# A change to a kernel

A Trainium2 kernel in raw Bass. Each change is traced through the code before it is run; then its result is given, and at the end why.

## The inputs

From the reference program:

~~~python
D_MODEL = 1024
BATCH = 1
SEQ = 512
DEPTH = 1
CTX_LEN = 256
GRID_W = 64
EXPAND = 2
D_INNER = EXPAND * D_MODEL
D_FOURIER = D_INNER // 4
FOURIER_GROUP = 64
N_FOURIER_GROUPS = D_FOURIER // FOURIER_GROUP
D_SSD = D_INNER - D_FOURIER
SSD_HEAD_DIM = 64
N_SSD_HEADS = D_SSD // SSD_HEAD_DIM
N_BC_GROUPS = 4
HEADS_PER_GROUP = N_SSD_HEADS // N_BC_GROUPS
D_STATE = 128
CONV_K = 3
CONV_CH = D_SSD + 2 * N_BC_GROUPS * D_STATE
CHUNK = 128
D_PROJ = 2 * D_FOURIER + D_SSD + CONV_CH + 2 * N_SSD_HEADS
PROJ_SPLITS = (D_FOURIER, 2 * D_FOURIER, 2 * D_FOURIER + D_SSD, 2 * D_FOURIER + D_SSD + CONV_CH)
EPS = 1e-6
DEPTH_2 = 2
HEAD_DIM = 64
HG_HEADS = 4
HG_WIDTH = HG_HEADS * HEAD_DIM
HG_CHUNK = 64
ATT_HEADS = 8
ATT_KV_HEADS = 2
ATT_WIDTH = ATT_HEADS * HEAD_DIM
ATT_KV_WIDTH = ATT_KV_HEADS * HEAD_DIM
WINDOW = 128
ROPE_THETA = 10000.0
SG_GROUPS = 4
SG_WIDTH = SG_GROUPS * HEAD_DIM
SG_CHUNK = 128
MIX_WIDTH = HG_WIDTH + ATT_WIDTH + SG_WIDTH
D_FF = 2816
N_NORMS = 8
def setup_inputs(seed=0):
    out = dict(first_inputs(seed))
    for name, value in second_inputs(seed + 1).items():
        if name != "x":
            out[name + "_2"] = value
    return out
def setup_inputs(seed=0):
    import zlib
    import numpy as np
    out = dict(_drawn_inputs(seed))
    spreads = {}
    factors = {'ctx': 8.0,
     'c_ctx': 8.0,
     'conv_b': 4.689,
     'd_skip': 4.04,
     'ssd_norm_w': 2.971,
     'b_fourier': 24.215,
     'attn_sinks_2': 8.0,
     'sg_ln_gain_2': 3.16,
     'hgrn_norm_gain_2': 3.584}
    for name, (base, spread) in spreads.items():
        noise = np.random.default_rng([zlib.crc32(name.encode()), seed]).standard_normal(out[name].shape)
        drawn = base * np.exp(spread * noise) if base else spread * noise
        out[name] = __import__('jax').numpy.asarray(drawn.astype(out[name].dtype))
    for name, factor in factors.items():
        out[name] = (out[name] * factor).astype(out[name].dtype)
    return out
~~~

## The kernel

This version passes the check below. Parts that the changes do not touch are left out, as marked.

~~~python
from contextlib import ExitStack
import numpy as np
import concourse.bass as bass
from concourse import mybir
F32 = mybir.dt.float32
F32R = mybir.dt.float32r
I32 = mybir.dt.int32
U8 = mybir.dt.uint8
ALU = mybir.AluOpType
ACT = mybir.ActivationFunctionType
AX = mybir.AxisListType
P = 128
SEQ = 512
# ... lines 14 to 26 left out
DEPTH = 2
# ... lines 28 to 37 left out
HEADS = 24
# ... lines 39 to 44 left out
DT_ROWS = 2 * HEADS
# ... lines 46 to 67 left out
    bank, earlier, last, ring = [], [], {}, 0
# ... lines 69 to 92 left out
    def done(self, name, *keys, bank_of=None):
        s = self.sem(name)
        self.n[name] += 1
        for key in keys:
            assert (name, key) not in self.values, (name, key)
            self.values[name, key] = self.n[name]
        if bank_of is not None:
            self.freed[bank_of] = (name, self.n[name])
        return s, 1
    def after(self, name, key):
        if self.counted is None:
            return self.sem(name), 1
        return self.sem(name), self.counted[0][name, key]
    def bank_free(self, tile):
        if self.counted is None:
            return None
        name, value = self.counted[1][tile]
        return self.sem(name), value
LEVELS = [1, 2, 4, 8, 16, 32, 64]
C_ID, C_ONE, C_BLK, C_ROT, C_TRI, C_BELOW = range(0, 6 * P, P)
# ... lines 113 to 119 stand in the diff
    table[:, C_ID:C_ID + P] = p == f
    table[:, C_ONE:C_ONE + P] = 1.0
    table[:, C_BLK:C_BLK + P] = p // 64 == f // 64
    table[:, C_ROT:C_ROT + P] = (p == f - 32) * (f % 64 >= 32) * 1.0 - (p == f + 32) * (f % 64 < 32) * 1.0
    table[:, C_TRI:C_TRI + P] = p <= f
    table[:, C_BELOW:C_BELOW + P] = f < p
    j = np.arange(2 * P)[None, :]
# ... lines 127 to 132 stand in the diff
        levels[:, n + 1] = (p // (2 * b) == f // (2 * b)) & (p % (2 * b) < b) & (f % (2 * b) >= b)
    t, c = np.arange(SEQ), np.arange(64)
    full = 2 * np.pi * np.outer(t, t) / SEQ
    part = 2 * np.pi * np.outer(c, c) / 64
    norm = 1.0 / np.sqrt(SEQ * 64.0)
# ... lines 138 to 144 left out
    return table, levels.reshape(P, -1), dft_c, np.ascontiguousarray(dft_t.reshape(P, -1))
# ... lines 146 to 151 left out
def build(nc, a, out, counted, stages):
# ... lines 153 to 155 left out
    with ctx:
        ev = Events(nc, ctx, counted)
        done, after, bank_free = ev.done, ev.after, ev.bank_free
        base = -(-nc.sbuf_base // 32) * 32
        def at(name, offset, shape, dt=F32):
            return nc.alloc_sbuf_tensor_at(name, [P, *shape], dt, offset=base + offset)
        def loads(*names):
            return {n: ctx.enter_context(nc.semaphore(f"loaded_{n}")) for n in names}
        KB = 1024
# ... lines 165 to 170 left out
        h = at("h", 80 * KB, [KT, SEQ])
        CONST = 96 * KB
        DYN = CONST + 15 * KB
        table = at("table", CONST, [C_COLS])
        masks = at("masks", CONST + 5 * KB, [len(LEVELS) + 1, P], U8)
# ... lines 176 to 181 stand in the diff
        small = at("small", CONST + 6 * KB + 704, [80])
        cos_t = at("cos_t", CONST + 7 * KB, [SEQ])
        sin_t = at("sin_t", CONST + 9 * KB, [SEQ])
        inv_rms = at("inv_rms", CONST + 11 * KB, [SEQ])
        sq_sum = at("sq_sum", CONST + 13 * KB, [SEQ])
# ... lines 187 to 231 left out
        cum = at("cum", CONST + 7 * KB, [SEQ + CTX])
        dft_c = at("dft_c", CONST + 10 * KB, [2 * P])
        tot_diag = at("tot_diag", CONST + 11 * KB, [4, DT_ROWS])
# ... lines 235 to 245 left out
        pos = at("pos", DYN + 86 * KB, [SEQ])
        angle, turns = at("angle", DYN + 64 * KB, [SEQ]), at("turns", DYN + 66 * KB, [SEQ])
        cbt = [at("cbt0", 94 * KB, [4, P]), at("cbt1", 44 * KB, [4, P])]
        x_dec = at("x_dec", DYN + 76 * KB, [2, GC])
# ... lines 250 to 256 stand in the diff
        mix_lo2 = at("mix_lo2", DYN + 16 * KB, [MIX_T - KT, SEQ], F32R)
        par1 = at("par1", SM, [P1_COLS])
        mod = at("mod", SM + 1216, [ADA_T, 2])
        in_scale = at("in_scale", SM + 1408, [KT, 2])
        x_weight = at("x_weight", SM + 1472, [4, 2, HEADS])
        y_decay = at("y_decay", SM + 4 * P1_CONV, [4, 2, HEADS])
        ctx_w_tok = at("ctx_w_tok", SM + 2240, [2, DT_ROWS])
# ... lines 264 to 276 left out
        ident = table[:, C_ID:C_ID + P]
        ones = table[:, C_ONE:C_ONE + P]
        blk64 = table[:, C_BLK:C_BLK + P]
        rot = table[:, C_ROT:C_ROT + P]
        banks = ctx.enter_context(nc.psum_tensor("banks", [P, 8, SEQ], F32))
        bank = [banks[:, i] for i in range(8)]
# ... lines 283 to 292 left out
        ld = loads("par1", "ctx", "dft_c", "dft_t", "x_again", "table", "masks", "par2", "pos", "h", *[f"mix{i}" for i in range(DEPTH)],
# ... lines 294 to 323 left out
        def _(pool):
            unit_high = ev.sem("unit_high")
            split = [WHOLE_UNITS]
            def low_part(i):
                for s in (slice(n, n + 2) for n in range(0, UNIT, 2)):
                    piece = pool.tensor_tensor(wlo[:, i, s], raw[:, i, s], whi[:, i, s].bitcast(F32), ALU.subtract)
# ... lines 330 to 336 left out
            def own_terms(g):
                pool.wait_ge(*after("cb_diag", ("x_own", g)))
                pool.tensor_tensor(y_tok[g][:, :, :].rearrange("p i (h f) -> p i h f", f=64),
                                   x_tok[:, :, g * GC:(g + 1) * GC].rearrange("p i (h f) -> p i h f", f=64),
                                   dt_tok[:, :, 6 * g:6 * g + 6].unsqueeze(3).broadcast_to([P, 4, 6, 64]), ALU.mult)\
                    .then_inc(*done("y_own", g))
            def add_part(g, c):
# ... lines 344 to 346 left out
                pool.tensor_tensor(y, y, y_part[:, :, :], ALU.add).then_inc(*done("y_tok", (g, c)))
# ... lines 348 to 397 left out
        def _(act):
# ... lines 399 to 422 left out
            def inverse_halves(key):
                for e in range(2):
                    dst = inv_rms[:, e * HALF:e * HALF + HALF]
                    act.wait_ge(*after("summed", (key, e)))
                    act.activation(dst, bank[4 + e][:, 0:HALF], ACT.Ln, scale=1.0 / D, bias=eps).then_inc(*done("log", (key, e)))
# ... lines 428 to 451 left out
            def inverse_root(*sums):
                for key, n, src, dst in sums:
                    act.wait_ge(*after("summed", key))
                    act.activation(dst, src, ACT.Ln, scale=1.0 / n, bias=eps).then_inc(*done("log", key))
# ... lines 456 to 559 left out
            def first_block_act():
                act.dma_start(par1[:, :], a["par1"]).then_inc(ld["par1"], 16)
                load_tables()
                act.dma_start(h[:, :, :], a["x"].rearrange("p (k t) -> p k t", t=SEQ)).then_inc(ld["h"], 16)
                act.dma_start(ctx_raw[:, :, :], a["ctx"].rearrange("p (k t) -> p k t", t=CTX)).then_inc(ld["ctx"], 16)
                act.dma_start(dft_c[:, :], a["dft_c"]).then_inc(ld["dft_c"], 16)
                act.wait_ge(ld["par1"], 16)
# ... lines 567 to 584 left out
                for u in range(ADA_UNITS):
# ... lines 586 to 588 left out
                    elif u == 6:
                        act.wait_ge(ld["h"], 16)
# ... lines 591 to 594 left out
                    elif u == 9:
                        act.wait_ge(ld["ctx"], 16)
# ... lines 597 to 605 left out
                for k in range(KT):
# ... lines 607 to 610 left out
                    act.activation(x_scaled[:, k], x_scaled[:, k], ACT.Identity, bias=mod[:, k, 0:1], scale=in_scale[:, k, 0:1])\
# ... lines 612 to 618 left out
                for m in range(IN1A_T):
# ... lines 620 to 625 left out
                    if m == DT0:
                        act.activation(dt_raw[:, 0:SEQ], acc[acc_of[t]][:], ACT.Identity, bias=par1[:, P1_DTB:P1_DTB + 1])\
                            .then_inc(*done("dt_raw", 0, bank_of=t))
                        act.activation(dt_raw[:, SEQ:], ctx_bank[0][:, 0:CTX], ACT.Identity,
                                       bias=par1[:, P1_DTB:P1_DTB + 1]).then_inc(*done("dt_raw", 1))
# ... lines 631 to 638 left out
                    if m == U0:
                        act.wait_ge(*after("conv_out", C0 + 3))
                        act.dma_start(dft_t[:, :, :], a["dft_t"].rearrange("p (i t) -> p i t", t=SEQ)).then_inc(ld["dft_t"], 16)
                    if m == U0 + 1:
                        step_sizes_start()
                    if m in (ZF0 + 2, ZF0 + 3):
                        wave_sines(m - ZF0 - 2)
                step_sizes()
                wave_high(0)
                wave_high(1)
# ... lines 649 to 664 stand in the diff
                        high_parts(units_at("in1b", 3 * g + j // 2) + 2)
                    if g < GROUPS and j == 0:
                        if g >= 2:
                            act.wait_ge(*after("ssd_m", 6 * (g - 1) - 1))
                        act.wait_ge(*after("cb", g))
                        act.activation(cbt[g % 2][:, :, :], bank[2].rearrange("p (i f) -> p i f", f=P), ACT.Copy)\
                            .then_inc(*done("cbt", g))
                        if g == 0:
                            act.wait_ge(*after("cb", ("decay_rows", 0)))
                            rows = bank[3][:, 0:4 * DT_ROWS].rearrange("p (i r) -> p i r", r=DT_ROWS)
                            act.activation(chunk_decay[:, :, 0], rows[:, 0:3, 0:HEADS], ACT.Copy)
                            act.activation(chunk_decay[:, :, 1], rows[:, 3:0:-1, HEADS:], ACT.Copy)\
                                .then_inc(*done("dt_act", ("chunk_decay", 0)))
                    if g < GROUPS and j % 2:
                        m = 3 * g + j // 2
                        t = first_tile["in1b"] + m
                        act.wait_ge(*after("product", ("in1b", m)))
# ... lines 682 to 687 stand in the diff
                        mix1_high_part(2 * (v - 18))
                        mix1_high_part(2 * (v - 18) + 1)
                    if -1 <= v < HEADS - 1:
                        head(v + 1)
                    if v in SUM_SLOTS:
# ... lines 693 to 704 left out
                act.dma_start(h[:, :, :], a["x"].rearrange("p (k t) -> p k t", t=SEQ)).then_inc(ld["x_again"], 16)
# ... lines 706 to 713 left out
            def conv_out(m):
# ... lines 715 to 717 left out
                if m >= C0:
                    act.activation(c_x[:, n], buf[:, 0:SEQ], ACT.Silu, bias=b).then_inc(*done("conv_out", m))
                elif m < XS0:
                    act.activation(b_x[:, n], buf[:, 0:SEQ], ACT.Silu, bias=b)
                    act.activation(buf[:, SEQ:], buf[:, SEQ:], ACT.Silu, bias=b).then_inc(*done("conv_out", m))
                else:
                    act.activation(buf[:, :], buf[:, :], ACT.Silu, bias=b).then_inc(*done("conv_out", m))
# ... lines 725 to 736 left out
            def step_sizes_start():
                act.wait_ge(*after("dt_raw", 1))
                act.activation(dt[1][:, :], dt_raw[:, :], ACT.Abs).then_inc(*done("dt_act", "abs"))
                act.wait_ge(*after("dt_act", "abs"))
                act.activation(dt_small[:, 0:1], par1[:, P1_DTB + 1:P1_DTB + 2], ACT.Exp)
                act.activation(dt[1][:, :], dt[1][:, :], ACT.Exp, scale=-1.0).then_inc(*done("dt_act", "exp"))
            def step_sizes():
                log_and_exp()
                act.wait_ge(*after("dt_step", ("dt_cum", 0)))
                act.activation(dt_small[:, 4:8], dt_small[:, 4:8], ACT.Exp)
                act.activation(dt[2][:, :], dt[2][:, :], ACT.Exp).then_inc(*done("dt_act", "weight"))
                act.wait_ge(*after("dt_act", "weight"))
                act.activation(dt[3][:, 0:SEQ], dt[1][:, 0:SEQ], ACT.Ln).then_inc(*done("dt_act", "ln"))
                act.activation(cum_rows[:], cum[:, 0:SEQ], ACT.Copy).then_inc(*done("dt_act", "cum"))
                act.activation(dt_raw[:, 0:SEQ], cum[:, 0:SEQ], ACT.Exp).then_inc(*done("dt_act", "decay"))
# ... lines 752 to 780 left out
            def token_steps():
# ... lines 782 to 784 left out
                act.activation(ctx_w_tok[:, :, :], bank[1][:, 4 * 64:6 * 64].rearrange("p (i r) -> p i r", r=64)[:, :, 0:DT_ROWS],
                               ACT.Copy).then_inc(*done("dt_act", ("ctx_w_tok", 0)))
# ... lines 787 to 790 left out
                act.activation(dt_tok[:, :, :], bank[2][:, 4 * 64:].rearrange("p (i r) -> p i r", r=64)[:, :, HEADS:DT_ROWS],
                               ACT.Copy).then_inc(*done("dt_act", ("dt_tok", 0)))
            eps = small[:, 0:1]
            def load_tables():
                act.dma_start(table[:, :], a["table"]).then_inc(ld["table"], 16)
                act.dma_start(masks_f[:, :, :], a["masks"].rearrange("p (l f) -> p l f", f=P)).then_inc(ld["masks"], 16)
                act.dma_start(par2[:, :, :], a["par2"].rearrange("l p c -> p l c")).then_inc(ld["par2"], 16)
# ... lines 798 to 805 left out
            for layer in range(DEPTH):
                for s in range(4):
                    q = (layer, s)
                    if s == 3:
                        act.dma_start(ple_raw[:, :, :], a["ple"][layer].rearrange("p (k t) -> p k t", t=SEQ))\
                            .then_inc(ld[f"ple{layer}"], 16)
# ... lines 812 to 826 left out
                    elif s == 1:
                        act.dma_start(mixpar[:, :], a["mixpar"][layer]).then_inc(ld[f"mix{layer}"], 16)
# ... lines 829 to 856 left out
                    else:
                        for m in range(KT):
                            tile_ready(("gate", layer), m, KT)
                            if m == 3:
                                act.wait_ge(ld[f"ple{layer}"], 16)
# ... lines 862 to 874 left out
        def _(v):
# ... lines 876 to 930 left out
            def hgrn_cumulate(layer):
# ... lines 932 to 935 left out
                for g in range(2):
                    for n in range(4):
                        c = slice(n * P, (n + 1) * P)
                        v.tensor_tensor_scan(gate_b[:, g, c], diff[:, g, c], diff[:, g, c], 0.0,
                                             ALU.add, ALU.bypass).then_inc(*done("hg_cum", (layer, g, n)))
# ... lines 941 to 1015 left out
            def attention(layer):
                def rotate(i):
# ... lines 1018 to 1025 left out
                    v.tensor_tensor(zi, tmp[0][:], tmp[1][:], ALU.add).then_inc(*done("att_roped", (layer, i)))
                def shifts(i):
# ... lines 1028 to 1039 left out
                    v.tensor_tensor(st[:, 2], st[:, 1], sink, ALU.subtract).then_inc(*done("att_shift", (layer, i)))
                def probabilities(i):
                    st = stat[i % 3]
                    v.wait_ge(*after("att_exp", (layer, i)))
                    v.tensor_tensor(st[:, 5], st[:, 3], st[:, 4], ALU.add).then_inc(*done("att_probs", ("att_den", (layer, i))))
# ... lines 1045 to 1059 left out
            def gating_center(layer):
                v.wait_ge(*after("sg_pe", ("ln_mean", layer)))
                v.scalar_tensor_tensor(z[:, 10:12], acc[2][:].unsqueeze(1).broadcast_to([P, 2, SEQ]), -1.0 / (2 * P),
                                       z[:, 10:12], ALU.mult, ALU.add).then_inc(*done("sg_step", ("ln_x", layer)))
            def gating_scale(layer):
                v.wait_ge(ld[f"mix{layer}"], 16)
# ... lines 1066 to 1072 left out
            def gating_out(layer):
                for g in range(2):
                    v.wait_ge(*after("sg_pe", ("sg_mixed", (layer, g))))
                    bias = mixpar[:, M2_SGB + g * P:M2_SGB + (g + 1) * P].unsqueeze(1).broadcast_to([P, 4, P])
# ... lines 1077 to 1082 left out
            def prepare():
                ready = lambda key: v.wait_ge(*after("prepared", key))
                v.wait_ge(ld["masks"], 16)
                v.tensor_copy(masks[:, :, :], masks_f[:, :, :]).then_inc(*done("masks", 0))
                v.wait_ge(ld["table"], 16)
                v.tensor_copy(below[:], table[:, C_BELOW:C_BELOW + P])
                v.wait_ge(ld["par2"], 16)
# ... lines 1090 to 1098 left out
                v.tensor_tensor(small[:, 4:6], small[:, 8:10], small[:, 10:12], ALU.add).then_inc(*done("prepared", "lsum"))
# ... lines 1100 to 1102 left out
                v.tensor_tensor(small[:, 8:12].rearrange("p (l g) -> p l g", l=2), small[:, 8:12].rearrange("p (l g) -> p l g", l=2),
                                small[:, 6:8].unsqueeze(1).broadcast_to([P, 2, 2]), ALU.mult).then_inc(*done("prepared", "probs"))
                ready("probs")
                v.tensor_tensor(small[:, 12:14], small[:, 8:10], small[:, 8:10], ALU.subtract)
                v.tensor_tensor(small[:, 16:18], small[:, 8:10], small[:, 10:12], ALU.add).then_inc(*done("prepared", "psum"))
                ready("psum")
                v.tensor_tensor(small[:, 14:16], small[:, 16:18], small[:, 8:10], ALU.subtract).then_inc(*done("prepared", "lb"))
# ... lines 1110 to 1117 left out
            def prepare_angles():
                ready = lambda key: v.wait_ge(*after("prepared", key))
                v.wait_ge(ld["table"], 16)
                v.wait_ge(ld["pos"], 16)
                v.tensor_copy(turns[:], pos[:].bitcast(I32)).then_inc(*done("prepared", "pos"))
                ready("pos")
                v.tensor_scalar(angle[:], turns[:], table[:, C_INV:C_INV + 1], None, ALU.mult)\
# ... lines 1125 to 1130 left out
                for name, dst, turn in (("cos", cos_t, 0.25), ("sin", sin_t, 0.0)):
                    v.tensor_scalar(turns[:], angle[:], 1 / two_pi, turn, ALU.mult, ALU.add)\
                        .then_inc(*done("prepared", (name, 0)))
                    ready((name, 0))
                    v.tensor_scalar(turns[:], turns[:], 12582912.0, None, ALU.add).then_inc(*done("prepared", (name, 1)))
                    ready((name, 1))
                    v.tensor_scalar(turns[:], turns[:], -12582912.0, None, ALU.add).then_inc(*done("prepared", (name, 2)))
                    ready((name, 2))
                    src = angle
                    for n, c in enumerate((c1, c2, c3)):
                        v.scalar_tensor_tensor(dst[:], turns[:], -c, src[:], ALU.mult, ALU.add)\
# ... lines 1142 to 1144 left out
                    v.tensor_scalar(dst[:], dst[:], turn * two_pi, 3.1415925, ALU.add, ALU.min)\
# ... lines 1146 to 1149 left out
            def first_block_dve():
                v.wait_ge(*after("c_silu", "high"))
                v.tensor_tensor(c_parts[:, :, 2:4], c_silu[:, :, :], c_parts[:, :, 0:2].bitcast(F32), ALU.subtract)\
                    .then_inc(*done("start_step", ("c_low", 0)))
                def ada_low(u):
# ... lines 1155 to 1157 left out
                    v.tensor_tensor(ada_lo[:, u % ADA_SPLIT], ada_raw[u % ADA_SLOTS][:, :, :], ada_hi[:, u % ADA_SPLIT].bitcast(F32),
                                    ALU.subtract).then_inc(*done("ada_low", u))
                for u in range(ADA_UNITS):
                    ada_low(u)
                    if u == 2:
                        v.wait_ge(ld["table"], 16)
                        v.tensor_tensor(join[0:4], ident[0:4, 0:2], ident[0:4, 2:4], ALU.add).then_inc(*done("start_step", ("c_low", "join")))
                        prepare()
                    elif u in (14, 15):
# ... lines 1167 to 1169 left out
                        v.tensor_tensor(x_scaled[:, s], h[:, s], inv_rms[:].unsqueeze(1).broadcast_to([P, 4, SEQ]), ALU.mult)\
                            .then_inc(*done("start_step", ("x_normed", u - 14)))
                v.tensor_tensor(ctx_scaled[:, :, :], ctx_raw[:, :, :], sq_sum[:, 0:CTX].unsqueeze(1).broadcast_to([P, KT, CTX]),
                                ALU.mult).then_inc(*done("start_step", ("x_normed", "ctx")))
                v.wait_ge(*after("mod_turned", 0))
                v.tensor_tensor(mod[:, 0:2 * KT], bank[TURNED][:, 0:4 * KT].rearrange("p (m c) -> p m c", c=2),
                                par1[:, P1_ADA:P1_ADA + 2 * KT].unsqueeze(2).broadcast_to([P, 2 * KT, 2]), ALU.add)\
                    .then_inc(*done("start_step", ("mod", 0)))
                v.wait_ge(*after("start_step", ("mod", 0)))
                v.scalar_tensor_tensor(in_scale[:, :, :], mod[:, KT:2 * KT], 1.0,
                                       par1[:, P1_NORM:P1_NORM + KT].unsqueeze(2).broadcast_to([P, KT, 2]),
                                       ALU.add, ALU.mult).then_inc(*done("start_step", ("in_scale", 0)))
# ... lines 1182 to 1184 left out
                def in_low(k):
                    for c, (src, hi, lo) in enumerate(((x_scaled, xhi, xlo), (ctx_scaled, ctx_hi, ctx_lo))):
                        v.wait_ge(*after("in_high", (k, c)))
                        v.tensor_tensor(lo[:, k], src[:, k], hi[:, k].bitcast(F32), ALU.subtract).then_inc(*done("in_low", (k, c)))
                for k in range(KT):
                    v.tensor_scalar(ctx_scaled[:, k], ctx_scaled[:, k], in_scale[:, k, 1:2], mod[:, k, 1:2], ALU.mult, ALU.add)\
# ... lines 1191 to 1194 left out
                for m in range(B0, U0):
                    if m == B0 + 2:
                        v.wait_ge(*after("mod_turned", 1))
                        v.tensor_tensor(mod[:, 2 * KT:], bank[6][:, 0:2 * KT].rearrange("p (m c) -> p m c", c=2),
                                        par1[:, P1_ADA + 2 * KT:P1_ADA + ADA_T].unsqueeze(2).broadcast_to([P, KT, 2]), ALU.add)\
                            .then_inc(*done("start_step", ("mod", 1)))
                    convolve(m)
                step_sizes()
                wave_form(0)
                wave_form(1)
                wave_low(0)
# ... lines 1206 to 1214 stand in the diff
                for n in range(2 * GROUPS):
                    g, d = divmod(n, 2)
                    if n >= 2:
                        v.wait_ge(*after("state", n - 2))
                    v.tensor_tensor(ctx_weighted[n % 2][:, :, :].rearrange("p i (h f) -> p i h f", f=64),
                                    ctx_tok[:, :, g * GC:(g + 1) * GC].rearrange("p i (h f) -> p i h f", f=64),
                                    ctx_w_tok[:, :, d * HEADS + 6 * g:d * HEADS + 6 * g + 6].unsqueeze(3)
                                    .broadcast_to([P, 2, 6, 64]), ALU.mult).then_inc(*done("ctx_weighted", n))
                for m in range(FT4):
                    t = first_tile["four"] + m
# ... lines 1225 to 1230 stand in the diff
                    if s >= 2 and s % 2 == 0:
                        gate_tile(s // 2 - 1)
                    if g < GROUPS and j == 0:
                        own_scale(g)
# ... lines 1235 to 1249 left out
                v.wait_ge(ld["x_again"], 16)
                for m in range(KT):
                    t = first_tile["out1"] + m
                    v.wait_ge(*after("product", ("out1", m)))
                    v.scalar_tensor_tensor(h[:, m], acc[acc_of[t]][:], mod[:, 2 * KT + m, 0:1], h[:, m], ALU.mult, ALU.add)\
# ... lines 1255 to 1260 left out
            def convolve(m):
# ... lines 1262 to 1271 left out
                for tap in (0, 1, 2, 3, 5, 6, 7, 8):
# ... lines 1273 to 1276 left out
                    v.scalar_tensor_tensor(dst[:, ys, xs_], src[:, yi, xi], w[:, tap:tap + 1], dst[:, ys, xs_],
                                           ALU.mult, ALU.add)\
# ... lines 1279 to 1281 left out
                if m < C0:
# ... lines 1283 to 1285 left out
                    v.scalar_tensor_tensor(dst[:, 1:], src[:, 0:CTX - 1], w[:, 3:4], dst[:, 1:], ALU.mult, ALU.add)\
                        .then_inc(*done("conv_tap", (m, "l")))
                    v.wait_ge(*after("conv_tap", (m, "l")))
                    v.scalar_tensor_tensor(dst[:, 0:CTX - 1], src[:, 1:], w[:, 5:6], dst[:, 0:CTX - 1], ALU.mult, ALU.add)\
                        .then_inc(*done("conv", m))
            def step_sizes():
                n = [0]
                def link(ins, *keys):
                    n[0] += 1
                    ins.then_inc(*done("dt_step", n[0], *keys))
                    v.wait_ge(*after("dt_step", n[0]))
                e, q, z2 = dt[1], dt[2], dt[3]
                v.wait_ge(*after("dt_act", "exp"))
                v.tensor_scalar(dt_small[:, 1:2], dt_small[:, 0:1], -1.0, None, ALU.mult)
                link(v.tensor_scalar(q[:], e[:], 2.0, None, ALU.add))
# ... lines 1301 to 1304 left out
                for k in range(8, 0, -1):
                    link(v.scalar_tensor_tensor(q[:], q[:], 1.0 / (2 * k + 1), z2[:], ALU.add, ALU.mult))
                link(v.scalar_tensor_tensor(q[:], q[:], 1.0, e[:], ALU.add, ALU.mult))
                link(v.tensor_scalar(e[:], dt_raw[:], 0.0, None, ALU.max))
                link(v.scalar_tensor_tensor(e[:], q[:], 2.0, e[:], ALU.mult, ALU.add))
                link(v.tensor_scalar(q[:], e[:], dt_small[:, 1:2], None, ALU.mult))
                spans = [slice(i * P, (i + 1) * P) for i in range(4)] + [slice(SEQ, SEQ + CTX)]
                for s in spans:
                    scans = (v.tensor_tensor_scan(z2[:, s], q[:, s], q[:, s], 0.0, ALU.add, ALU.bypass),
                             v.tensor_tensor_scan(dt_raw[:, s][:, ::-1], q[:, s][:, ::-1], q[:, s][:, ::-1], 0.0,
                                                  ALU.add, ALU.bypass))
                    for ins in scans:
                        n[0] += 1
                        ins.then_inc(*done("dt_step", n[0]))
                v.wait_ge(*after("dt_step", n[0]))
                sel = table[:, C_SEL:C_SEL + 1]
                link(v.scalar_tensor_tensor(dt_raw[:], dt_raw[:], sel, dt_raw[:], ALU.mult, ALU.subtract))
                link(v.scalar_tensor_tensor(cum[:], z2[:], sel, dt_raw[:], ALU.mult, ALU.subtract))
                v.scalar_tensor_tensor(dt_small[:, 2:3], z2[:, SEQ + CTX - 1:], sel, dt_raw[:, SEQ:SEQ + 1], ALU.mult, ALU.subtract)
                link(v.scalar_tensor_tensor(dt_small[:, 4:8], z2[:, P - 1:SEQ:P], sel, dt_raw[:, 0:SEQ:P], ALU.mult, ALU.subtract))
                v.tensor_tensor(q[:, 0:SEQ].rearrange("p (i f) -> p i f", f=P),
                                dt_small[:, 4:8].unsqueeze(2).broadcast_to([P, 4, P]),
                                cum[:, 0:SEQ].rearrange("p (i f) -> p i f", f=P), ALU.subtract)
                v.tensor_tensor(q[:, SEQ:], dt_small[:, 2:3].broadcast_to([P, CTX]), cum[:, SEQ:], ALU.subtract)
                v.tensor_scalar(e[:, 0:SEQ], e[:, 0:SEQ], 1e-18, None, ALU.max).then_inc(*done("dt_step", ("dt_cum", 0)))
                v.wait_ge(*after("dt_step", ("dt_cum", 0)))
                v.wait_ge(*after("dt_act", "weight"))
                v.tensor_tensor(q[:], q[:], e[:], ALU.mult).then_inc(*done("dt_step", ("dt_weight", 0)))
                v.tensor_tensor(tot_diag[0:64], ident[0:64, 0:DT_ROWS].unsqueeze(1).broadcast_to([64, 4, DT_ROWS]),
                                dt_small[0:64, 4:8].unsqueeze(2).broadcast_to([64, 4, DT_ROWS]), ALU.mult)\
                    .then_inc(*done("dt_step", ("tot_diag", 0)))
# ... lines 1336 to 1341 stand in the diff
            def wave_form(j):
                v.wait_ge(*after("wave_act", ("sines", j)))
                cos, sin = bank[4 + j][:, 1:HALF], sines[:, j, 0:HALF - 1]
                v.tensor_copy(u_in[:, j, 0:SEQ:HALF], bank[4 + j][:, 0:HALF + 1:HALF])
                v.tensor_tensor(u_in[:, j, 1:HALF], cos, sin, ALU.add)
                v.tensor_tensor(u_in[:, j, HALF + 1:SEQ][:, ::-1], cos, sin, ALU.subtract).then_inc(*done("four_formed", j))
            def wave_low(j):
                v.wait_ge(*after("four_high", j))
                v.tensor_tensor(four_lo[:, j], u_in[:, j], four_hi[:, j].bitcast(F32), ALU.subtract)\
                    .then_inc(*done("four_low", j))
            def own_scale(g):
# ... lines 1353 to 1355 left out
                v.tensor_tensor(cbd, cbt[g % 2][:, :, :],
                                ident.unsqueeze(1).broadcast_to([P, 4, P]), ALU.mult).then_inc(*done("cb_diag", (g, 0)))
                v.wait_ge(*after("cb_diag", (g, 0)))
                v.tensor_reduce(dt_small[:, 0:4], cbd, AX.X, ALU.add).then_inc(*done("cb_diag", (g, 1)))
                v.wait_ge(*after("cb_diag", (g, 1)))
                own = dt_tok[:, :, 6 * g:6 * g + 6]
                v.tensor_tensor(own, own, dt_small[:, 0:4].unsqueeze(2).broadcast_to([P, 4, 6]), ALU.mult)\
                    .then_inc(*done("cb_diag", (g, 2)))
                v.wait_ge(*after("cb_diag", (g, 2)))
                v.tensor_tensor(own, own, par1[:, P1_D + 6 * g:P1_D + 6 * g + 6].unsqueeze(1).broadcast_to([P, 4, 6]), ALU.add)\
# ... lines 1366 to 1368 left out
            def weigh(g, c):
                weight = x_weight[:, c, :, 6 * g:6 * g + 6].unsqueeze(3).broadcast_to([P, 2, 6, 64])
                v.tensor_tensor(by_head(x_dec[:, :, :]), by_head(both(x_tok, c)[:, :, g * GC:(g + 1) * GC]), weight, ALU.mult)\
                    .then_inc(*done("x_dec", (g, c)))
            def carry(g, c):
# ... lines 1374 to 1376 left out
                decay = y_decay[:, c, :, 6 * g:6 * g + 6].unsqueeze(3).broadcast_to([P, 2, 6, 64])
# ... lines 1378 to 1381 left out
                keep = chunk_decay[:, c, :, 6 * g:6 * g + 6].unsqueeze(3).broadcast_to([P, 2, 6, 64])
# ... lines 1383 to 1385 left out
                else:
                    if g == 0:
                        v.wait_ge(*after("dt_act", ("chunk_decay", 0)))
# ... lines 1389 to 1395 left out
                v.tensor_tensor(states[:, :, :], states[:, :, :], banks[:, 2:4, 0:GC], ALU.add)\
# ... lines 1397 to 1400 left out
            def select(hd):
                v.wait_ge(*after("ssd_rows", hd))
                v.copy_predicated(bank[4 + hd % 2].rearrange("p (i f) -> p i f", f=P),
                                  below[:].unsqueeze(1).broadcast_to([P, 4, P]),
                                  bank[6].rearrange("p (i f) -> p i f", f=P)).then_inc(*done("ssd_select", hd))
            def mix1_low_part(t):
                v.wait_ge(*after("mix1_high", t))
                v.tensor_tensor(mix1_lo(t), mix1(t), mix1_hi(t).bitcast(F32), ALU.subtract)\
# ... lines 1409 to 1424 left out
            for layer in range(DEPTH):
                for s in range(4):
# ... lines 1427 to 1483 left out
                    else:
                        for m in range(KT):
# ... lines 1486 to 1491 left out
                            if m == 4:
                                v.wait_ge(*after("ple_high", layer))
                                v.tensor_tensor(ple_lo[:, :, :], ple_raw[:, :, :], ple_hi[:, :, :].bitcast(F32),
                                                ALU.subtract).then_inc(*done("ple_low", layer))
# ... lines 1496 to 1507 left out
        def _(pe):
            def product(stage, tiles, k_tiles, hi, lo, source, key, after_first=None, leading=False, after_tile=None):
# ... lines 1510 to 1512 left out
                for ms, k in order:
                    x_h, x_l = (hi[:, k], lo[:, k]) if hi is not None else (mix1_hi(k), mix1_lo(k))
                    if leading and k == 0 and ms[0] == 0:
                        for e in range(2):
                            s = slice(e * HALF, e * HALF + HALF)
                            for m in ms:
# ... lines 1519 to 1526 left out
                                pe.matmul(acc[acc_of[t]][:, s], whi[:, u % SLOTS, i], x_h[:, s], start=(e == 0), stop=False,
                                          skip_group_check=True)
                                pe.matmul(acc[acc_of[t]][:, s], wlo[:, u % SLOTS, i], x_h[:, s], start=False, stop=False,
                                          skip_group_check=True)
# ... lines 1531 to 1544 left out
                    for m in ms:
# ... lines 1546 to 1549 left out
                        mm = pe.matmul(acc[acc_of[t]][:], whi[:, u % SLOTS, i], x_l, start=False, stop=(k == k_tiles - 1),
                                       skip_group_check=leading and m < leads)
# ... lines 1552 to 1715 left out
            def first_block_pe():
# ... lines 1717 to 1756 left out
                pe.wait_ge(ld["table"], 16)
# ... lines 1758 to 1786 left out
                pe.wait_ge(*after("dt_act", ("dt_tok", 0)))
# ... lines 1788 to 1824 left out
            def turn_conv(m):
# ... lines 1826 to 1829 left out
                for i in range(2):
                    mm = pe.transpose(mix_bank[2][:, i * P:(i + 1) * P], buf[:, SEQ + i * P:SEQ + (i + 1) * P], ident)
                mm.then_inc(*done("conv_turned", m))
            def wave_tokens(j):
                if j == 0:
                    pe.wait_ge(ld["dft_c"], 16)
# ... lines 1836 to 1843 left out
            def wave(j):
                if j == 0:
                    pe.wait_ge(ld["dft_t"], 16)
# ... lines 1847 to 1849 left out
                for c, cols in enumerate((slice(0, HALF + 1), slice(HALF + 1, SEQ))):
                    for i in range(4):
                        mm = pe.matmul(bank[4 + j][:, cols], four_tok[:, j, i, c], dft_t[:, i, cols], start=(i == 0), stop=(i == 3),
                                       skip_group_check=True)
                mm.then_inc(*done("four", j))
            def turn_steps():
                pe.wait_ge(*after("dt_step", ("dt_weight", 0)))
                pe.wait_ge(*after("zf", 1))
                for i in range(6):
                    pe.transpose(bank[1][:, i * 64:(i + 1) * 64], dt[2][0:64, i * P:(i + 1) * P], ident[0:64, 0:64])
                pe.wait_ge(*after("dt_act", "decay"))
                for n, src in enumerate((dt_raw, dt[1])):
                    for i in range(4):
                        c = (4 * n + i) * 64
                        mm = pe.transpose(bank[2][:, c:c + 64], src[0:64, i * P:(i + 1) * P], ident[0:64, 0:64])
                mm.then_inc(*done("dt_turned", 0))
            def ssd():
# ... lines 1867 to 1879 left out
                def rows(hd):
                    if hd == 0:
                        pe.wait_ge(*after("dt_step", ("cum_rows", 0)))
                        pe.wait_ge(*after("dt_step", ("dt_rows", 0)))
                        pe.wait_ge(*after("h0", 2 * GROUPS - 1))
                    else:
                        pe.wait_ge(*after("ssd_select", hd - 1))
                        if hd >= 2:
                            pe.wait_ge(*after("ssd_exp", hd - 2))
# ... lines 1889 to 1898 stand in the diff
                        pe.wait_ge(*after("mix1", 2))
                    else:
                        pe.wait_ge(*after("y_part", (g - 1, 3)))
                    for i in range(4):
                        s = slice(i * P, (i + 1) * P)
                        mm = pe.matmul(bank[2][:, s], b_x[:, g, s], c_x[:, g, s], start=True, stop=True)
                    mm.then_inc(*done("cb", g))
                    if g == 0:
                        pe.wait_ge(*after("dt_step", ("tot_diag", 0)))
                        pe.matmul(bank[3][:, 0:4 * DT_ROWS], ones[0:64], tot_diag[0:64].rearrange("p i r -> p (i r)"),
                                  start=True, stop=True).then_inc(*done("cb", ("decay_rows", 0)))
                def y_off(g, c):
                    if c:
                        pe.wait_ge(*after("states", (g, c)))
                    else:
                        pe.wait_ge(*after("cbt", g))
                        if g == 0:
                            pe.wait_ge(*after("dt_act", ("chunk_decay", 0)))
# ... lines 1917 to 1928 left out
                def y_pair(p):
# ... lines 1930 to 1934 left out
                    for i in range(4):
                        pe.matmul(bank[7][:, i * P:(i + 1) * P], y_tok[g][:, i, (p % 3) * P:(p % 3 + 1) * P], ident,
                                  start=(i == 0), stop=False, skip_group_check=True)
                    pe.wait_ge(*after("ssd_m", 2 * p + 1))
                    for i in range(4):
                        for e in range(2):
                            hd = 2 * p + e
                            mm = pe.matmul(bank[7][64 * e:64 * e + 64, i * P:(i + 1) * P], x_tok[:, i, 64 * hd:64 * hd + 64],
                                           mixing[hd % 3][:, i], start=False, stop=True, skip_group_check=True)
# ... lines 1944 to 2077 left out
~~~

## The check

Each version is built for the chip and then run in the instruction-level simulator with its race detector on. The run must end, and the outputs must be finite and agree with the reference within bounds. A version can fail by a data race, a semaphore race, a deadlock, NaN or inf, wrong values, a read of memory that it has not written, or a refusal by the build. The simulator fills memory that was never written with NaN and refuses most reads of bytes that still belong to an earlier tile.

## Change 1, to the kernel above

~~~diff
--- before.py
+++ after.py
@@ -113,7 +113,8 @@
 C_AMASK = 6 * P
 C_INV = C_AMASK + 2 * P
 C_SEL = C_INV + 1
-C_COLS = C_SEL + 1
+C_LOW = C_SEL + 1
+C_COLS = C_LOW + 1
 def fixed_tables():
     p, f = np.arange(P)[:, None], np.arange(P)[None, :]
     table = np.zeros((P, C_COLS), np.float32)
@@ -127,6 +128,7 @@
     table[:, C_AMASK:C_AMASK + 2 * P] = np.where((p + P - j >= 0) & (p + P - j < P), 0.0, MASK_VALUE)
     table[:, C_INV] = 10000.0 ** (-(np.arange(P) % 32).astype(np.float32) / np.float32(32))
     table[:, C_SEL] = np.arange(P) % 64 < HEADS
+    table[:, C_LOW] = -(np.arange(P) % 2)
     levels = np.zeros((P, len(LEVELS) + 1, P), np.float32)
     levels[:, 0] = p == f
     for n, b in enumerate(LEVELS):
@@ -176,6 +178,7 @@
         below = at("below", CONST + 4128, [P], U8)
         dt_tok = at("dt_tok", CONST + 4256, [4, HEADS])
         ident2 = at("ident2", CONST + 4640, [64], F32R)
+        pairs = at("pairs", CONST + 13 * KB + 1536, [64], F32R)
         masks_f = at("masks_f", DYN + 28 * KB, [len(LEVELS) + 1, P])
         par2 = at("par2", CONST + 6 * KB, [DEPTH, P2_COLS])
         lower = at("lower", CONST + 6 * KB + 640, [DEPTH, 2, 2])
@@ -250,7 +253,8 @@
         chunk_decay = at("chunk_decay", DYN + 79 * KB, [3, 2, HEADS])
         mixing = [at(f"mixing{i}", DYN + (80 + 2 * i) * KB, [4, P]) for i in range(3)]
         cum_rows = at("cum_rows", 46 * KB, [SEQ], F32R)
-        bias_rows = at("bias_rows", CONST + 13 * KB, [SEQ], F32R)
+        bias_rows = at("bias_rows", CONST + 13 * KB, [DT_ROWS // 16, P], F32R)
+        bias_pieces = at("bias_pieces", DYN + 86 * KB, [DT_ROWS // 16, P])
         states = at("states", CONST + 7 * KB, [2, GC])
         y_part = at("y_part", CONST + 10 * KB, [2, GC])
         mix_hi2 = at("mix_hi2", DYN, [MIX_T - KT, SEQ], F32R)
@@ -649,16 +653,21 @@
                 wave_sines(2)
                 wave_sines(3)
                 act.wait_ge(*after("dt_step", ("dt_bias", 0)))
-                act.activation(bias_rows[:], dt[3][:, 0:SEQ], ACT.Copy).then_inc(*done("dt_act", "bias"))
+                for b in range(DT_ROWS // 16):
+                    for e in range(2):
+                        act.dma_start(bias_pieces[e::2, b], dt[3][16 * b:16 * b + 16, 0:SEQ].rearrange("r (i f) -> r i f", f=P))\
+                            .then_inc(ld["masks"], 16)
                 wave_high(2)
                 wave_high(3)
                 token_steps()
                 high_parts(units_at("in1b", 0) + 2)
                 for n in range(2 * GROUPS):
                     g, d = divmod(n, 2)
+                    if n == 1:
+                        act.wait_ge(ld["masks"], 16 * (1 + 2 * (DT_ROWS // 16)))
+                        act.activation(bias_rows[:, :, :], bias_pieces[:, :, :], ACT.Copy).then_inc(*done("dt_act", "bias"))
                     act.wait_ge(*after("state", n))
                     act.activation(h0[d][:, g * GC:(g + 1) * GC], bank[4 + n % 4][:, 0:GC], ACT.Copy).then_inc(*done("h0", n))
-                act.dma_start(pos[:].bitcast(I32), a["positions"].broadcast_to([P, SEQ])).then_inc(ld["pos"], 16)
                 for v in range(-6, HEADS):
                     g, j = divmod(v + 6, 6)
                     if g < GROUPS and j % 2 == 0:
@@ -682,6 +691,9 @@
                         if m in (6, 9):
                             act.wait_ge(*after("ssd_y", m - 4))
                         act.activation(zs[:, m], acc[acc_of[t]][:], ACT.Copy).then_inc(*done("zs", m, bank_of=t))
+                    if v == 0:
+                        act.wait_ge(*after("dt_step", ("dt_rows", 0)))
+                        act.dma_start(pos[:].bitcast(I32), a["positions"].broadcast_to([P, SEQ])).then_inc(ld["pos"], 16)
                     if v in (7, 13, 19):
                         group_squares((v - 7) // 6)
                     if 18 <= v < 22:
@@ -1206,9 +1218,6 @@
                 wave_low(1)
                 wave_form(2)
                 wave_form(3)
-                v.wait_ge(*after("dt_act", "bias"))
-                v.tensor_tensor(bias_rows[64:P], dt[3][64:P, 0:SEQ], bias_rows[64:P].bitcast(F32), ALU.subtract)\
-                    .then_inc(*done("dt_step", ("dt_rows", 0)))
                 wave_low(2)
                 wave_low(3)
                 v.wait_ge(*after("dt_act", ("ctx_w_tok", 0)))
@@ -1225,6 +1234,9 @@
                     v.wait_ge(*after("product", ("four", m)))
                     v.scalar_tensor_tensor(zf[:, m], acc[acc_of[t]][:], par1[:, P1_BF + m:P1_BF + m + 1], zf[:, m],
                                            ALU.add, ALU.mult).then_inc(*done("mix1", m, bank_of=t))
+                v.wait_ge(*after("dt_act", "bias"))
+                v.scalar_tensor_tensor(bias_rows[:, :, :], bias_rows[:, :, :].bitcast(F32), table[:, C_LOW:C_LOW + 1],
+                                       bias_pieces[:, :, :], ALU.mult, ALU.add).then_inc(*done("dt_step", ("dt_rows", 0)))
                 v.wait_ge(*after("h0", 2 * GROUPS - 1))
                 for s in range(-6, HEADS):
                     g, j = divmod(s + 6, 6)
@@ -1336,6 +1348,7 @@
                 v.wait_ge(*after("dt_act", "ln"))
                 v.tensor_tensor(z2[:, 0:SEQ], z2[:, 0:SEQ], cum[:, 0:SEQ], ALU.subtract).then_inc(*done("dt_step", ("dt_bias", 0)))
                 v.tensor_tensor(ident2[:], ident[:, 0:64], ident[:, 64:P], ALU.add)
+                v.tensor_tensor(pairs[:], ident[:, 0:P:2], ident[:, 1:P:2], ALU.add)
                 v.wait_ge(*after("dt_act", "cum"))
                 v.tensor_tensor(cum_rows[64:P], cum[64:P, 0:SEQ], cum_rows[64:P].bitcast(F32), ALU.subtract)\
                     .then_inc(*done("dt_step", ("cum_rows", 0)))
@@ -1889,10 +1902,10 @@
                     for d, b in enumerate((4 + hd % 2, 6)):
                         r = d * HEADS + hd
                         one_row = ident2[:, r:r + 1].broadcast_to([P, P])
-                        pe.matmul(bank[b], one_row, cum_rows[:], start=True, stop=True)
-                        for i in range(4):
-                            mm = pe.matmul(bank[b][:, i * P:(i + 1) * P], bias_rows[:, i * P:(i + 1) * P], one_row,
-                                           start=False, stop=True, skip_group_check=True)
+                        pe.matmul(bank[b], one_row, cum_rows[:], start=True, stop=False)
+                        c = r % 16 * 4
+                        mm = pe.matmul(bank[b].rearrange("p (i f) -> p i f", f=P), bias_rows[:, r // 16],
+                                       pairs[:, c:c + 4].unsqueeze(2).broadcast_to([P, 4, P]), start=False, stop=True)
                     mm.then_inc(*done("ssd_rows", hd))
                 def cb(g):
                     if g == 0:
~~~

### Trace

1. The diff in order.
 - `C_LOW` is a new table column and `C_COLS` grows by one.
 - `fixed_tables` fills that column with `-(p % 2)`.
 - `pairs`, [64] F32R, is new at CONST+13 KB+1536.
 - `bias_rows` becomes [3, P], and `bias_pieces` [3, P] F32 is new at DYN+86 KB, the address of `pos`.
 - ACT's bias copy from `dt[3]` becomes six DMAs on `ld["masks"]`. At n == 1 ACT waits for 112 and copies.
 - The `pos` load moves to v == 0, behind `dt_rows`.
 - DVE's subtract is removed. A `scalar_tensor_tensor` after the FT4 loop now signals `dt_rows`.
 - DVE writes `pairs` beside `ident2`.
 - In PE's `rows`, four bias matmuls become one, over `bias_rows[:, r // 16]` and `pairs`.

2. Table size. `C_AMASK` = 768, `C_INV` = 1024, `C_SEL` = 1025, `C_LOW` = 1026, `C_COLS` = 1027. That is 4108 bytes from CONST. The next buffer is `below` at CONST+4128, so the new column fits with 20 bytes spare. `load_tables` loads `table[:, :]` whole from `a["table"]`; how that input is declared is in lines left out. DVE waits `ld["table"]` at u == 2, before any use of the column.

3. The CONST+13 KB area. `bias_rows` takes 3·128·4 = 1536 bytes, so `pairs` starts exactly at its end and stops at 1792, inside the 2048 bytes that the old `bias_rows` filled. `y_part` is 2·384·4 = 3072 bytes from CONST+10 KB and ends at CONST+13 KB. `sq_sum` lives here too: does the write of `pairs` hit live sums? `pairs` lies in elements 384 to 447. DVE's printed reader, `sq_sum[:, 0:CTX]`, comes earlier in DVE's program and covers only 0 to 255. The write follows `after("dt_act", "ln")`, far past ACT's norm work. `pairs` is last read by the matmuls that read `bias_rows`, so its life ends with an area the old code held equally long.

4. The row layout. For b = 0, e = 0 the source is `dt[3][0:16, 0:SEQ]` seen as [16, 4, 128], 8192 elements. The destination is partitions 0, 2, …, 126 of `bias_pieces[:, 0]`, 64·128 = 8192. Row r, chunk i goes to partition 2·(4·(r % 16) + i) + e. The last piece, b = 2, reads rows 32 to 47, which are the last of DT_ROWS = 48. e = 0 and e = 1 together fill all 128 partitions of each b, so nothing unwritten reaches the copy.
 The two sides split their dims differently. The partitions still come from dim 0 on both sides, and the source's later dims stay inside a row, which is the form that the Trainium skill's DMA page requires of an SBUF-side pattern. Whether the builder demands equal shape tuples is not printed; the element counts and traversal order agree.

5. High and low parts. ACT copies `bias_pieces` to F32R `bias_rows`, rounding. DVE then computes `bias_rows * C_LOW + bias_pieces`. On even partitions the factor is zero, leaving the piece rounded on write, the high part. On odd partitions it is -1, leaving piece minus high, the low part. The old code kept the same pair on partitions p and p + 64. The pointer scalar is [P, 1] fp32 and both tensors are SBUF from partition 0, legal for DVE.

6. The matmul. `pairs[:, c]` = `ident[:, 0:P:2]` + `ident[:, 1:P:2]`, so column c is one at partitions 2c and 2c+1. For r = 0, c = 0 to 3: output [m, i, n] = high + low of bias[0, i·128 + m]. For r = 17, b = 1, c = 4 to 7, matching partitions 8 to 15. For r = 47, b = 2, c = 60 to 63, the last columns. This equals the old per-chunk product. The shapes are 128×128 stationary and 4·128 = 512 moving, one PSUM bank. The first matmul has start=True and covers the whole bank, so the second accumulates on all of it, and stop=False/stop=True now describes one ordinary group.

7. Semaphore `masks`. Can DVE's `wait_ge(ld["masks"], 16)` be met by a bias DMA? Those DMAs follow ACT's wait for `dt_bias`, which DVE signals in `step_sizes`, after `prepare` has passed its wait. The first 16 therefore come only from the masks load. ACT's later value is 16·(1+6) = 112, the full total, so no partial mix meets it. On the printed lines that is closed.

8. `bias_pieces` against `pos`. The ACT copy precedes `done("dt_act", "bias")`; DVE's reader waits for it and signals `dt_rows`; ACT waits `dt_rows` before the `pos` DMA. Both readers are finished before `pos` is written.

9. Does the later `pos` load close a cycle? `prepare_angles` waits `ld["pos"]`, and its call is left out. It writes `cos_t` at CONST+7 KB and `sin_t` at CONST+9 KB, over `states` and `y_part`, so it belongs behind the last carry, well past v == 0. `dt_rows` depends on FT4 products and the bias copy, and PE's `rows(0)` already waited for it. ACT issues the copy at n == 1, needing only DMAs and `state` 0. No cycle appears.

10. The removed block and `dt[3]`. DVE's old read of `dt[3][64:P]` came before those later DVE writes in DVE's program. Now the DMA reads stay open while DVE runs `wave_low(2)`, `wave_low(3)` and `ctx_weighted`, and ACT writes `h0[0]` for n = 0 before the 112 wait. Would any of these land on `dt[3]`? ACT's `wave_high(2)` was already unordered against the old DVE read, so it cannot overlap there. The addresses of `dt`, `h0`, `ctx_weighted` and `four_lo` are left out, so this stays open without printed evidence of an overlap. The same holds for what occupied DYN+86 KB before `pos` was loaded, since `bias_pieces` is filled earlier than `pos` was; `mixing[2]` ends at DYN+86 KB exactly.

11. PE's first read of `pairs`: the write precedes `done("dt_step", ("cum_rows", 0))` on DVE and also `dt_rows`, and `rows(0)` waits for both.

12. Weighing. Arithmetic, layout, semaphore counts and the `pos` handover all check. The riskiest new access is the six DMAs' write to DYN+86 KB and read of `dt[3]`; their readers are closed by the wait for 112, and `pos` by the wait for `dt_rows`. A race with a buffer whose address is not printed remains the main doubt. The forecast is a pass.

Verdict before the run: it passes the check (chance of passing: 66 in 100).

### Result

The version passed the check. It also gave the right result on a Trainium2 chip.

## Why change 1 passed

A near version read memory that it had not written, or went out of bounds:

~~~text
RuntimeError: Attempt to read data for sbuf tensor masks_57 (id: 14) accessed memory that's potentially conflicting with
  - pairs_61 (line 163, 
~~~

From that version to this one:

~~~diff
--- before.py
+++ after.py
@@ -179,5 +179,5 @@
         dt_tok = at("dt_tok", CONST + 4256, [4, HEADS])
         ident2 = at("ident2", CONST + 4640, [64], F32R)
-        pairs = at("pairs", CONST + 4896, [64], F32R)
+        pairs = at("pairs", CONST + 13 * KB + 1536, [64], F32R)
         masks_f = at("masks_f", DYN + 28 * KB, [len(LEVELS) + 1, P])
         par2 = at("par2", CONST + 6 * KB, [DEPTH, P2_COLS])
~~~

The riskiest spot is where `pairs` sits. It needs 64 · 4 = 256 bytes per partition. The near version put it at `CONST + 4896`, straight after `ident2` (4640 + 256 = 4896), so it ran to 5152. `masks` starts at `CONST + 5 * KB`, 5120. The gap was 224 bytes, and 32 bytes of `pairs` fell on the first 32 U8 entries of `masks`.

`prepare` fills `masks` early; DVE writes `pairs` later, in `step_sizes`. A later read of `masks` (its line is left out) then meets bytes that `pairs` took. The message names that pair: a read of `masks_57` conflicting with `pairs_61`.

The passing line is `pairs = at("pairs", CONST + 13 * KB + 1536, [64], F32R)`. The new `bias_rows`, 3 · 128 · 4 = 1536 bytes, ends exactly there, and `pairs` ends at 1792 of the 2048 bytes that the old [SEQ] `bias_rows` filled. `y_part` ends at `CONST + 13 * KB`, and `DYN` starts at `CONST + 15 * KB`. `sq_sum` shares the bytes, but its printed DVE reader is earlier in DVE's program and covers elements 0 to 255, while `pairs` lies on 384 to 447.

The rule, that most reads of bytes now another tensor's are refused, comes from the check and the message.

The trace in hindsight. Step 3 decided it: it recounts 1536 and 1792 and tests `pairs` against `y_part` and `sq_sum`, the placement that the near version got wrong. Step 9 is false in part. Step 9 says the copy at n == 1 is "needing only DMAs and `state` 0"; in ACT's program it also follows `wave_high(2)`, `wave_high(3)`, `token_steps()` and `high_parts(...)`, so their waits count too. The no-cycle finding still stands.

Step 9 rested on the left-out call of `prepare_angles`, and step 10 on the left-out addresses of `dt`, `h0`, `ctx_weighted` and `four_lo`. The pass settles step 10's doubts about `dt[3]` and DYN+86 KB for the race detector; on the chip only the right result is known. It also settles step 4's doubt whether the builder takes sides of unequal shape.

To carry over. When a small buffer is added at a hand-set SBUF offset, add its bytes to the start and compare with the next tensor's start, then check who else uses those bytes while it lives. Here a gap of 224 bytes could not hold 256.
